# Modulated transformer block with three token-mixing branches and a squared-ReLU MLP

A Trainium2 kernel in raw Bass, and a series of changes to it. Each change is traced through the code, then its result is given.

The sync queue streams weight chunks into the four slots of `raw`; ACT copies each chunk that is to be split to a high part in `whi` or `whi2`, DVE subtracts to make the low part in `wlo` or `wlo2`, and `pe` multiplies with both parts into the `main` banks. A `Phase` object per stage turns a chunk or block number into semaphore counts: `hi_made` and `lo_made` count splits, while `w_used` and `blk_done` tell ACT that `pe` has left a slot. The "ada" phase makes eight panels of modulation sums, which ACT copies to `am` and `pe` turns into columns of `side`. Later phases form the token-mixing branches, the output projection, a normalisation and the "mlp" loop over `f` and `i`, with "mlp" chunk 0 already split at the end of "out". In most phases ACT and DVE run one chunk ahead, which is why the calls read `split(name, it, k + 1)`.

## The inputs

The reference program's inputs, by name, type and shape:

~~~text
x: float32 [1, 256, 2048]
c: float32 [1, 2048]
ctx: float32 [1, 256, 2048]
c_ctx: float32 [2048]
w_ada: float32 [1, 2048, 12288]
b_ada: float32 [1, 12288]
w_in: float32 [1, 2048, 13824]
hgrn_lb: float32 [1, 2, 1024]
hgrn_norm: float32 [1, 1024]
pool_w: float32 [1, 4, 256, 256]
pool_scale: float32 [1, 1024]
attn_sink: float32 [1, 8]
w_branch: float32 [1, 3, 1024, 2048]
w_out: float32 [1, 2048, 2048]
ln1_g: float32 [1, 2048]
ln1_b: float32 [1, 2048]
w_ff1: float32 [1, 2048, 8192]
w_ff2: float32 [1, 8192, 2048]
ln2_g: float32 [1, 2048]
ln2_b: float32 [1, 2048]
~~~

## The kernel

This version passes the check below. Parts that the changes do not touch are left out, as marked.

~~~python
from contextlib import ExitStack
import numpy as np
import concourse.bass as bass
from concourse import mybir
F32 = mybir.dt.float32
F32R = mybir.dt.float32r
U8 = mybir.dt.uint8
ALU = mybir.AluOpType
ACT = mybir.ActivationFunctionType
AX = mybir.AxisListType.X
P = 128
D = 2048
T = 256
C = 256
KT = D // P
PW = 512
CK = 4
HEADS = 8
HD = 128
GRID_W = 64
ALPHA = 2.0 ** 0.25
LN_EPS = 1e-5
RMS_EPS = 1e-6
SCALE = HD ** -0.5
NEG = -1e30
WINDOWS = (2, 4, 8, 16)
LEVELS = (128, 64, 32, 16, 8, 4, 2, 1, 0)
PAN_AQ, PAN_AI, PAN_AG, PAN_AF, PAN_B, PAN_CQ, PAN_CKV, PAN_GATE = 0, 2, 4, 6, 10, 12, 14, 15
V_C, V_CC, V_BADA, V_NORM, V_PSC, V_L1G, V_L1B, V_L2G, V_L2B, V_SINK, NV = (
    0, 16, 32, 128, 136, 144, 160, 176, 192, 208, 216)
K_ID, K_TRI, K_COS, K_SIN, K_SEL, NK = 0, 128, 384, 640, 896, 898
PAIRED = "sa" * 4
GATED = ("sa" * 4 + "ss") * 2
BRANCHES = (0, 2, 1)
PHASES = [
# ... lines 36 to 45 left out
class Phase:
    former = None
    def __init__(self, name, n, body, panels, before):
        self.name, self.n, self.body, self.panels = name, n, body, panels
        (self.r0, self.c0, self.a0, self.g0, self.u0, self.f0) = before
        self.at = [l for l, kind in enumerate(body) if kind == "s"] + [len(body)]
        self.ns = body.count("s")
        self.na = body.count("a")
        self.blocks = sum(b for _, b, _ in panels)
        self.u = sum(c - 1 for c, _, _ in panels)
        self.f = {e: sum(b for _, b, x in panels if x == e) for e in "AV"}
    def after(self):
        n = self.n
        return (self.r0 + n * len(self.body), self.c0 + n * self.ns, self.a0 + n * self.na,
                self.g0 + n * self.blocks, self.u0 + n * self.u, {e: self.f0[e] + n * self.f[e] for e in "AV"})
    def raw(self, it, local):
        return (self.r0 + local) % 4, it * (4 * len(self.body)) + 16 * ((self.r0 + local) // 4 + 1)
    def parity(self, s):
        return (self.c0 + s) % 2
    def split_count(self, it, s):
        return it * self.ns + (self.c0 + s + 1)
    def blocks_before(self, it, panel):
        return it * self.blocks + (self.g0 + sum(b for _, b, _ in self.panels[:panel]))
    def released(self, it, s):
        s -= 2
        end, used = 0, 0
        for p, (n, _, _) in enumerate(self.panels):
            if s < end:
                break
            if s < end + n - 1:
                return "w_used", it * self.u + (self.u0 + used + s - end + 1)
            end += n
            used += n - 1
            if s == end - 1:
                return "blk_done", self.blocks_before(it, p + 1)
        return "blk_done", self.blocks_before(it, 0)
    def bank_free(self, it, panel, b):
        n = {e: self.f0[e] + sum(k for _, k, x in self.panels[:panel] if x == e) for e in "AV"}
        who = self.panels[panel - 1][2]
        if isinstance(it, int) and it + panel == 0:
            who = self.former
        return who, it * self.f[who] + (n[who] - 4 + b + 1)
def phases():
    out, before, former = {}, (0, 0, 0, 0, 0, {"A": 0, "V": 0}), None
    for name, n, body, panels in PHASES:
        out[name] = Phase(name, n, body, panels, before)
        out[name].former = former
        before, former = out[name].after(), panels[-1][2]
    return out
PH = phases()
KINDS = "".join(body * n for _, n, body, _ in PHASES)
def reuse_needs(ph, its, local):
    split, sums = [], []
    for it in its:
        before = KINDS[:max(0, ph.r0 + it * len(ph.body) + local - 3)]
        split.append(before.count("s") - it * ph.ns)
        sums.append(before.count("a") - it * ph.na)
    former = {KINDS[max(0, ph.r0 + it * len(ph.body) + local - 4)] for it in its}
    return max(split), max(sums), former
def build(nc, vecs, cst, rcnt, masks, xT, w_ada, w_in, pool_w, w_br, w_out, w_f1, w_f2, outT):
    with ExitStack() as ctx:
        KB = 1024
        SIZE = 222 * KB + 512
        arena = ctx.enter_context(nc.sbuf_tensor("arena", [P, SIZE // 4], F32))
        base = (nc.sbuf_base - SIZE) // 32 * 32
        def at(name, shape, off, dt=F32):
            return nc.alloc_sbuf_tensor_at(name, shape, dt, offset=base + int(off))
        raw = at("raw", [P, 4, CK, PW], 0)
        whi = at("whi", [P, 2, CK, PW], 32 * KB, F32R)
        wlo = at("wlo", [P, 2, CK, PW], 48 * KB, F32R)
        whi2 = at("whi2", [P, 2, CK, PW], 64 * KB, F32R)
        wlo2 = at("wlo2", [P, 2, CK, PW], 80 * KB, F32R)
        hL = at("hL", [P, KT, 2, T], 64 * KB, F32R)
        acc = at("acc", [P, KT, T], 64 * KB)
        hC = at("hC", [P, KT, 2, C], 96 * KB, F32R)
        mk_in = at("mk_in", [P, 7, P], 96 * KB)
        q_t = at("q_t", [P, HEADS, T], 96 * KB)
        ya = at("ya", [P, HEADS, T], 104 * KB)
        cq = at("cq", [P, HEADS, T], 112 * KB)
        xb = at("xb", [P, HEADS, T], 120 * KB)
        pw_sb = at("pw_sb", [P, 8, 256], 96 * KB)
        rc_sb = at("rc_sb", [P, 4, T], 104 * KB)
        ax = at("ax", [P, KT, T], 96 * KB)
        res = at("res", [P, KT, T], 112 * KB)
# ... lines 130 to 138 left out
        st = at("st", [P, 2 * HEADS, HD], 176 * KB)
        sR = at("sR", [P, KT, P], 176 * KB, F32R)
        ak = at("ak", [P, 2, C + T], 184 * KB)
        av = at("av", [P, 4, 256], 188 * KB)
# ... lines 143 to 178 left out
        main = ctx.enter_context(nc.psum_tensor("main", [P, 4, 512], F32))
        side = ctx.enter_context(nc.psum_tensor("side", [P, 4, 512], F32))
        ADA_PS = 448
        def sem(name):
            return ctx.enter_context(nc.semaphore(name))
        raw_full = [sem(f"raw_full{i}") for i in range(4)]
        hi_made, lo_made, ada_used = sem("hi_made"), sem("lo_made"), sem("ada_used")
        released = {"w_used": sem("w_used"), "blk_done": sem("blk_done")}
        w_used, blk_done = released["w_used"], released["blk_done"]
        freed = {"A": sem("freed_by_act"), "V": sem("freed_by_dve")}
        (cst_in, x_in, pool_ld, ax_ld, stored, silu_sig, silu_in, silu_hi, silu_lo, mods_ps, h_tmp, h_hi, h_lo,
# ... lines 190 to 198 left out
            "pool_y m_done m_lo ax_in mean_ps mu_in cen_done sq_done var_ps rstd_in h2_tmp h2_hi "
            "h2_lo acc_zero hid_lo passed res_done y_out cleared").split())
        def wait(eng, semaphore, value):
            eng.wait_ge(semaphore, value)
            if not isinstance(value, int):
                eng.sem_inc(passed, 1)
        def head_blocks(t, g, h):
            return t[:, bass.ts(g, 4)].rearrange("p e (n a h) -> p (e n) a h", a=2, h=h)
        def level_blocks(t, h):
            return t.rearrange("p e (n a h) -> p (e n) a h", a=2, h=h)
        def branch_phase(j, h):
            return ("gates", h + 2 * j) if j < 2 else ("last", h)
        def split_place(name, s):
            if name == "ada" and s < 32 and s % 4 >= 2:
                return whi2[:, s % 2], wlo2[:, s % 2]
            par = PH[name].parity(s)
            return whi[:, par], wlo[:, par]
        def keys_of(unit):
            return slice(384, 512) if unit % 2 == 0 else slice(256, 384)
        block = ctx.enter_context(nc.Block())
        @block.sync
        def _(sp):
            def load(name, it, local, src, its=None):
                ph = PH[name]
                split, sums, former = reuse_needs(ph, its or (it,), local)
                slot, _ = ph.raw(0, local)
                first = its[0] if its else it
                if "s" in former and first * ph.ns + split > 0:
                    wait(sp, lo_made, it * ph.ns + split)
                if "a" in former:
                    wait(sp, ada_used, it * ph.na + sums)
                sp.dma_start(raw[:, slot].rearrange("p a b -> p (a b)"), src).then_inc(raw_full[slot], 16)
            for n in range(32):
                load("ada", 0, n, w_ada[n])
            for n, panel in enumerate((PAN_AI, PAN_AI + 1, PAN_CKV)):
                for k in range(4):
                    load("vals", 0, 8 * n + 2 * k, w_in[4 * panel + k])
                    load("vals", 0, 8 * n + 2 * k + 1, w_ada[32 + 4 * n + k])
            def forget(i, its):
                for k in range(4):
                    load("forget", i, 2 * k, w_in[i * 4 + (4 * PAN_AF + k)], its)
                    load("forget", i, 2 * k + 1, w_ada[i * 4 + (44 + k)], its)
# ... lines 241 to 254 left out
            for j, branch in enumerate(BRANCHES):
                name, step, offset, its = ("gates", 2, 2 * j, (2 * j, 2 * j + 1)) if j < 2 else ("last", 1, 0, (0, 1))
                with sp.Fori(0, 2) as h:
                    it = h + offset
                    for p in range(2):
                        first = 10 * p if j < 2 else 6 * p
                        for k in range(4):
                            load(name, it, first + step * k,
                                 w_in[h * 8 + (4 * (PAN_GATE + 4 * branch + p) + k)], its)
                            if j < 2:
                                load(name, it, first + 2 * k + 1, w_ada[h * 8 + (64 + 16 * j + 4 * p + k)], its)
                        for k in range(2):
                            load(name, it, first + 4 * step + k, w_br[h * 4 + (8 * branch + 2 * p + k)], its)
            with sp.Fori(0, 4) as i:
                for k in range(4):
                    load("out", i, k, w_out[i * 4 + k], range(4))
            with sp.Fori(0, 4) as f:
                for half, w in enumerate((w_f1, w_f2)):
                    with sp.Fori(0, 4) as i:
                        for k in range(4):
                            load("mlp", f * 8 + i + 4 * half, k, w[f * 16 + i * 4 + k], range(32))
        @block.scalar
        def _(act):
            A = nc.scalar.activation
            drain = nc.scalar.drain
            def split(name, it, s):
                ph = PH[name]
                slot, full = ph.raw(it, ph.at[s])
                wait(act, raw_full[slot], full)
                ahead = 2 if name == "ada" and s < 32 else 0
                if name != "ada" or s >= 4:
                    which, count = ph.released(it, s - ahead)
                    wait(act, released[which], count)
                nc.scalar.copy(split_place(name, s)[0], raw[:, slot]).then_inc(hi_made, 1)
            def blk(name, it, panel, b):
                wait(act, blk_done, PH[name].blocks_before(it, panel) + (b + 1))
            act.dma_start(vv[:], vecs).then_inc(cst_in, 16)
            act.dma_start(cs[:], cst).then_inc(cst_in, 16)
            act.dma_start(mk_in[:].rearrange("p a b -> p (a b)"), masks).then_inc(cst_in, 16)
            act.dma_start(xin[:].rearrange("p k v t -> p (k v t)"), xT).then_inc(x_in, 16)
            wait(act, cst_in, 48)
            A(sm[:].rearrange("p v k -> p (v k)"), vv[:, V_C:V_C + 2 * KT], ACT.Sigmoid).then_inc(silu_sig, 1)
            wait(act, silu_in, 1)
            nc.scalar.copy(sR[:, :, 0:2], sm[:].rearrange("p v k -> p k v")).then_inc(silu_hi, 1)
            split("ada", 0, 0)
            def sums_out(t):
                blk("ada", 0, t, 0)
                if t >= 2:
                    wait(act, am_used, t - 1)
                nc.scalar.copy(am[0:4, t % 2], main[0:4, t % 4]).then_inc(freed["A"], 1)
            for n in range(32):
                split("ada", 0, n + 1)
                if n % 4 == 1 and n > 4:
                    sums_out(n // 4 - 1)
            sums_out(7)
            for t in range(3):
                for k in range(4):
                    split("vals", 0, 4 * t + k + 1)
                    if t == 0 and k == 0:
                        for kt in range(KT):
                            wait(act, h_tmp, kt + 1)
                            nc.scalar.copy(hC[:, kt, 0], ht[:, kt % 2, 0])
                            nc.scalar.copy(hL[:, kt, 0], ht[:, kt % 2, 1]).then_inc(h_hi, 1)
                for b in range(4):
                    blk("vals", 0, t, b)
                    if t < 2:
                        dst = (vc, vl)[b // 2][:, b % 2, PW * t:PW * (t + 1)]
                    elif b < 2:
                        dst = ak[:, b]
                    else:
                        dst = av[:, 2 * (b - 2):2 * (b - 1)].rearrange("p a n -> p (a n)")
                    nc.scalar.copy(dst, main[:, b]).then_inc(freed["A"], 1)
            def key_copy(it):
                wait(act, key_tr, it + 1)
                nc.scalar.copy(kcT[:], side[:, 0:2].rearrange("p a b -> p (a b)")).then_inc(key_cp, 1)
            def state_copy(it):
                wait(act, st_ps, it + 1)
                nc.scalar.copy(st[:, bass.ts(it, 4)].rearrange("p a b -> p (a b)"), side[:, 2]).then_inc(st_cp, 1)
            def gate_log(it, b):
                L = zLs[b % 2]
                drain()
                A(L[:], z4[:, b], ACT.Abs)
                drain()
                A(L[:], L[:], ACT.Exp, scale=-1.0)
                drain()
                A(L[:], L[:], ACT.Ln, bias=1.0).then_inc(z_log, 1)
            def gate_keys(it, b):
                wait(act, z_arg, it * 4 + (b + 1))
                A(kk[:, it * 4 + b], zm[:, C:], ACT.Exp, scale=-1.0)
                A(kc[:, b], zLs[b % 2][:, 0:C], ACT.Exp).then_inc(key_in, 1)
            def logits_out(it):
                drain()
                for b in range(4):
                    blk("forget", it, 0, b)
                    nc.scalar.copy(z4[:, b], main[:, b]).then_inc(freed["A"], 1)
            nc.scalar.preload_act_table_set("natural_log_exp_and_others")
            def forget(it, second):
                for k in range(4):
                    split("forget", it, k + 1)
                    if second and k == 0:
                        key_copy(it - 2)
                    if second and k == 1:
                        state_copy(it - 2)
                    if k:
                        gate_keys(it - 1, k - 1)
                    gate_log(it - 1, k)
                gate_keys(it - 1, 3)
                logits_out(it)
# ... lines 363 to 368 left out
            for k in range(8):
# ... lines 370 to 378 left out
                if k == 3:
                    for b in range(4):
                        blk("query", 0, 0, b)
                        nc.scalar.copy(q_t[:, b], main[:, b, 0:T]).then_inc(freed["A"], 1)
                if k == 5:
                    key_copy(3)
                if k == 6:
                    state_copy(3)
            def inverse_rms(i):
                wait(act, o_ms, i + 1)
                A(lv[1][:, 1].rearrange("p e t -> p (e t)"), side[:, 0:2].rearrange("p a b -> p (a b)"),
                  ACT.Ln, scale=1.0 / HD, bias=RMS_EPS)
                drain()
                A(lv[1][:, 1], lv[1][:, 1], ACT.Exp, scale=-0.5).then_inc(o_rs, 1)
            def swap(h):
                g4 = cq[:, 4 * h:4 * h + 4]
                drain()
                nc.scalar.copy(qs[0:64], g4[64:128])
                nc.scalar.copy(qs[64:128], g4[0:64])
                nc.scalar.copy(ks[0:64, 0], ak[64:128, h, C:])
                nc.scalar.copy(ks[64:128, 0], ak[0:64, h, C:]).then_inc(at_sw, 1)
            for i in range(2):
                for k in range(12):
# ... lines 402 to 416 left out
                    if k % 4 == 3 and k < 8:
                        for b in range(4):
                            blk("mix", i, k // 4, b)
                            if k == 3:
                                A(ya[:, i * 4 + b], main[:, b, 0:T], ACT.Sigmoid).then_inc(gs_sig, 1)
                            else:
                                nc.scalar.copy(cq[:, i * 4 + b], main[:, b, 0:T]).then_inc(freed["A"], 1)
            wait(act, vg_in, 2)
            swap(0)
            def gates(j, h, between):
                name, it = branch_phase(j, h)
                for k in range(12):
                    split(name, it, k + 1)
                    between(k)
                    if k in (3, 9):
                        p = k // 6
                        for b in range(4):
                            blk(name, it, 2 * p, b)
                            A(sg[:, b], main[:, b, 0:T], ACT.Sigmoid).then_inc(freed["A"], 1)
            for h in range(2):
                def attend(k):
# ... lines 438 to 446 left out
                    if 5 <= k <= 11 and k % 2 == 1:
                        e = (k - 5) // 2
                        wait(act, at_o, h * 4 + (e + 1))
                        nc.scalar.copy(cq[:, h * 4 + e], side[:, 3, 0:T]).then_inc(at_y, 1)
                    u = k - 3
                    if 0 <= u < 8:
# ... lines 453 to 466 left out
            for b in range(8):
                wait(act, pool_ps, b // 2 * 2 + 2 if b < 6 else b + 1)
                A(xb[:, b], side[:, (b % 7) // 2, (b % 7) % 2 * T:(b % 7) % 2 * T + T], ACT.Identity,
                  scale=vv[:, V_PSC + b:V_PSC + b + 1]).then_inc(pool_y, 1)
            act.dma_start(ax[:], xT.rearrange("p (k v t) -> p k v t", v=2, t=T)[:, :, 1]).then_inc(ax_ld, 16)
            with act.Fori(0, 2) as h:
                def residual(k):
                    if k == 5:
                        wait(act, ax_ld, 16)
                        nc.scalar.mul(ax[:, bass.ts(h, 8)], ax[:, bass.ts(h, 8)], ALPHA).then_inc(ax_in, 1)
# ... lines 477 to 479 left out
                    split("out", i, k + 1)
            def norm(n):
                nc.scalar.preload_act_table_set("natural_log_exp_and_others")
                wait(act, mean_ps, n + 1)
                A(mu[:], side[:, 0, 0:T], ACT.Copy, scale=1.0 / D).then_inc(mu_in, 1)
                for q in range(4):
                    wait(act, cen_done, 4 * n + q + 1)
                    A(sqb[:, 4 * q:4 * q + 4], res[:, 4 * q:4 * q + 4], ACT.Square).then_inc(sq_done, 1)
                wait(act, var_ps, n + 1)
                A(rstd[:], side[:, 1, 0:T], ACT.Ln, scale=1.0 / D, bias=LN_EPS)
                drain()
                A(rstd[:], rstd[:], ACT.Exp, scale=-0.5).then_inc(rstd_in, 1)
            split("mlp", 0, 1)
            norm(0)
            for q in range(4):
                if q == 3:
                    split("mlp", 0, 2)
                wait(act, h2_tmp, q + 1)
                for k in range(4 * q, 4 * q + 4):
                    last = A(h2[:, k, 0], res[:, k], ACT.Identity, scale=mods2[:, 2 * KT + k:2 * KT + k + 1],
                             bias=mods2[:, KT + k:KT + k + 1])
                last.then_inc(h2_hi, 1)
                for k in range(4 * q, 4 * q + 4):
                    A(ax[:, k], res[:, k], ACT.Identity, scale=vv[:, V_L1G + k:V_L1G + k + 1],
                      bias=vv[:, V_L1B + k:V_L1B + k + 1])
            def mlp(f, last):
                if isinstance(f, int) and f == 0:
                    for k in (2, 3):
                        split("mlp", 0, k + 1)
                with act.Fori(1 if isinstance(f, int) and f == 0 else 0, 4) as i:
                    for k in range(4):
                        split("mlp", f * 8 + i, k + 1)
                with act.Fori(0, 3) as i:
                    for k in range(4):
                        split("mlp", f * 8 + i + 4, k + 1)
                for k in range(3 if last else 4):
                    split("mlp", f * 8 + 7, k + 1)
            mlp(0, False)
            with act.Fori(1, 3) as f:
                mlp(f, False)
            mlp(3, True)
            norm(1)
            for q in range(4):
                wait(act, y_out, q + 1)
                act.dma_start(outT[:, 4 * q:4 * q + 4], acc[:, 4 * q:4 * q + 4]).then_inc(stored, 16)
            wait(act, stored, 64)
        @block.gpsimd
        def _(pool):
            pool.wait_ge(cst_in, 48)
            nc.gpsimd.tensor_copy(mk[:], mk_in[:])
            nc.gpsimd.memset(sR[:].rearrange("p k n -> p (k n)").bitcast(F32), 0.0).then_inc(cleared, 1)
            TT = nc.gpsimd.tensor_tensor
            drain = nc.gpsimd.drain
            def two_parts(out, src, count):
                one = ones[:, 0:1] if len(src.shape) == 2 else ones[:, 0:1].unsqueeze(2)
                one = one.to_broadcast(list(src.shape))
                TT(out[0], src, one, ALU.mult)
                drain()
                TT(out[1], src, out[0].bitcast(F32), ALU.subtract).then_inc(count, 1)
            def level_args(i, k):
                h = LEVELS[k]
                f, w = head_blocks(lf, i, h), head_blocks(lf, i + 2, h)
                q, key = level_blocks(lv[k % 2][:, 0], h), level_blocks(lv[k % 2][:, 1], h)
                shape = [P, q.shape[1], h]
                f_mid = f[:, :, 0, h - 1:h].to_broadcast(shape)
                w_mid = w[:, :, 1, 0:1].to_broadcast(shape)
                TT(q[:, :, 1], f[:, :, 1], f_mid, ALU.subtract)
                TT(q[:, :, 0], w[:, :, 0], w_mid, ALU.subtract)
                TT(key[:, :, 0], f_mid, f[:, :, 0], ALU.subtract)
                TT(key[:, :, 1], w_mid, w[:, :, 1], ALU.subtract).then_inc(lv_arg, 1)
            pool.wait_ge(st_cp, 4)
            for i in range(2):
# ... lines 552 to 578 left out
            def group_values(h):
                nc.gpsimd.tensor_copy(avg[:], av[:, :, HD * h:HD * (h + 1)]).then_inc(at_v, 1)
# ... lines 581 to 623 left out
            with pool.Fori(0, 4) as f:
                with pool.Fori(0, 4) as i:
                    for b in range(4):
                        drain()
                        wait(pool, freed["V"], f * 32 + i * 4 + (PH["mlp"].f0["V"] + b + 1))
                        TT(sqb[:, b], sqb[:, b], sqb[:, b], ALU.mult)
                        drain()
                        two_parts([hid[:, i * 4 + b, n] for n in range(2)], sqb[:, b], hid_lo)
        @block.vector
        def _(dve):
            TT, TS, STT = nc.vector.tensor_tensor, nc.vector.tensor_scalar, nc.vector.scalar_tensor_tensor
            drain = nc.vector.drain
            def split(name, it, s):
                ph = PH[name]
                dve.wait_ge(hi_made, ph.split_count(it, s))
                slot = ph.raw(0, ph.at[s])[0]
                hi, lo = split_place(name, s)
                TT(lo, raw[:, slot], hi.bitcast(F32), ALU.subtract).then_inc(lo_made, 1)
            def blk(name, it, panel, b):
                dve.wait_ge(blk_done, PH[name].blocks_before(it, panel) + (b + 1))
            def ada_sum(name, it, local, n, k):
                slot, full = PH[name].raw(it, local)
                wait(dve, raw_full[slot], full)
                if k == 0:
                    dve.wait_ge(asum_ps, n + 1)
                for j in range(CK):
                    s = sm[:, 0, k * CK + j:k * CK + j + 1]
                    if k == 0 and j == 0:
                        last = TS(asum[:], raw[:, slot, j], s, None, ALU.mult)
                    else:
                        drain()
                        last = STT(asum[:], raw[:, slot, j], s, asum[:], ALU.mult, ALU.add)
                last.then_inc(ada_used, 1)
            nc.vector.memset(ones[:], 1.0)
# ... lines 658 to 661 left out
            dve.wait_ge(silu_hi, 1)
            TT(sR[:, :, 2:4], sm[:].rearrange("p v k -> p k v"), sR[:, :, 0:2].bitcast(F32),
               ALU.subtract).then_inc(silu_lo, 1)
            for s in range(33):
                split("ada", 0, s)
            def modulate():
# ... lines 668 to 673 left out
                dve.wait_ge(x_in, 16)
                def lo(k):
                    dve.wait_ge(h_hi, k + 1)
                    TT(hC[:, k, 1], ht[:, k % 2, 0], hC[:, k, 0].bitcast(F32), ALU.subtract)
                    TT(hL[:, k, 1], ht[:, k % 2, 1], hL[:, k, 0].bitcast(F32), ALU.subtract).then_inc(h_lo, 1)
                for k in range(KT):
                    if k >= 2:
# ... lines 681 to 692 left out
            def gate_block(it, b, backward):
# ... lines 694 to 715 left out
                if backward:
                    nc.vector.tensor_copy(dst, back)
                TT(L[:, 0:C], L[:, 0:C], zm[:, 0:C], ALU.subtract).then_inc(z_arg, 1)
            def forget(it, backward):
                for k in range(4):
                    split("forget", it, k + 1)
                    ada_sum("forget", it, 2 * k + 1, it + 3, k)
                    if backward is not None:
                        gate_block(it - 1, k, backward)
# ... lines 725 to 734 left out
            for b in range(4):
                blk("query", 0, 1, b)
                nc.vector.tensor_copy(q_t[:, 4 + b], main[:, b, 0:T]).then_inc(freed["V"], 1)
            def level_operands(i, k):
                h = LEVELS[k]
# ... lines 740 to 765 left out
            def outputs(i):
                wait(dve, o_rs, i + 1)
                t = lv[1][:, 1].rearrange("p e t -> p (e t)")
                TT(t, t, side[:, 2:4].rearrange("p a b -> p (a b)"), ALU.mult)
                drain()
                for e in range(4):
                    last = STT(ya[:, i * 4 + e], lv[1][:, 1, e], vv[:, i * 4 + (V_NORM + e):i * 4 + (V_NORM + e + 1)],
                               ya[:, i * 4 + e], ALU.mult, ALU.mult)
                last.then_inc(y_done, 1)
            for i in range(2):
                for k in range(12):
# ... lines 777 to 798 left out
                    if k == 11:
                        for b in range(4):
                            blk("mix", i, 2, b)
                            nc.vector.tensor_copy(xb[:, i * 4 + b], main[:, b, 0:T]).then_inc(freed["V"], 1)
            def gates(j, h, between):
                name, it = branch_phase(j, h)
                for k in range(12):
# ... lines 806 to 810 left out
                    if q == 5:
                        for b in range(4):
                            blk(name, it, 2 * p + 1, b)
                            dst = mT[:, h * 8 + (4 * p + b)]
                            if j == 0:
                                dve.wait_ge(freed["A"], it * 8 + (PH[name].f0["A"] + 4 * p + b + 1))
                                TT(dst, sg[:, b], main[:, b, 0:T], ALU.mult).then_inc(freed["V"], 1)
                            else:
                                dve.sem_inc(passed, 1)
                                drain()
                                dve.wait_ge(freed["A"], it * 8 + (PH[name].f0["A"] + 4 * p + b + 1))
                                TT(gz[:, b % 2], sg[:, b], main[:, b, 0:T], ALU.mult).then_inc(freed["V"], 1)
                                drain()
                                last = TT(dst, dst, gz[:, b % 2], ALU.add)
# ... lines 825 to 879 left out
            def norm(n, then):
                dve.wait_ge(mu_in, n + 1)
                for q in range(4):
                    r4 = res[:, 4 * q:4 * q + 4]
                    TT(r4, r4, mu[:].unsqueeze(1).to_broadcast([P, 4, T]), ALU.subtract).then_inc(cen_done, 1)
                dve.wait_ge(rstd_in, n + 1)
                for q in range(4):
                    r4 = res[:, 4 * q:4 * q + 4]
                    drain()
                    last = TT(r4, r4, rstd[:].unsqueeze(1).to_broadcast([P, 4, T]), ALU.mult)
                    then(q, last)
            def to_mlp(q, last):
                last.then_inc(h2_tmp, 1)
                drain()
                for n in range(4):
                    k = 4 * q + n
                    TS(h4[:, n], res[:, k], mods2[:, 2 * KT + k:2 * KT + k + 1], mods2[:, KT + k:KT + k + 1],
                       ALU.mult, ALU.add)
                drain()
                dve.wait_ge(h2_hi, q + 1)
                rows = slice(4 * q, 4 * q + 4)
                TT(h2[:, rows, 1], h4[:], h2[:, rows, 0].bitcast(F32), ALU.subtract).then_inc(h2_lo, 1)
                if q == 2:
                    split("mlp", 0, 2)
            split("mlp", 0, 1)
            norm(0, to_mlp)
            dve.wait_ge(acc_zero, 1)
            def mlp(f, last):
                def first(i, chunks=range(4)):
                    for k in chunks:
                        split("mlp", f * 8 + i, k + 1)
                    for b in range(4):
                        dve.wait_ge(hid_lo, f * 16 + i * 4 + (b + 1))
                        blk("mlp", f * 8 + i, 0, b)
                        nc.vector.tensor_scalar_max(sqb[:, b], main[:, b, 0:T], 0.0).then_inc(freed["V"], 1)
                if isinstance(f, int) and f == 0:
                    first(0, (2, 3))
                with dve.Fori(1 if isinstance(f, int) and f == 0 else 0, 4) as i:
                    first(i)
                def second(i, n):
                    for k in range(n):
                        split("mlp", f * 8 + i + 4, k + 1)
                    for b in range(4):
                        dst = acc[:, i * 4 + b]
                        drain()
                        blk("mlp", f * 8 + i + 4, 0, b)
                        TT(dst, dst, main[:, b, 0:T], ALU.add).then_inc(freed["V"], 1)
                with dve.Fori(0, 3) as i:
                    second(i, 4)
                second(3, 3 if last else 4)
            mlp(0, False)
            with dve.Fori(1, 3) as f:
                mlp(f, False)
            mlp(3, True)
            drain()
            for k in range(KT):
                STT(res[:, k], acc[:, k], mods2[:, 3 * KT + k:3 * KT + k + 1], ax[:, k],
                    ALU.mult, ALU.add).then_inc(res_done, 1)
            drain()
            def to_out(q, last):
                drain()
                for k in range(4 * q, 4 * q + 4):
                    last = TS(acc[:, k], res[:, k], vv[:, V_L2G + k:V_L2G + k + 1], vv[:, V_L2B + k:V_L2B + k + 1],
                              ALU.mult, ALU.add)
                last.then_inc(y_out, 1)
            norm(1, to_out)
        @block.tensor
        def _(pe):
            mm = nc.tensor.matmul
            def bank(name, it, panel, b):
                ph = PH[name]
                who, count = ph.bank_free(it, panel, b)
                pe.wait_ge(freed[who], count)
            def weights(name, it, s):
                ph = PH[name]
                pe.wait_ge(lo_made, ph.split_count(it, s))
                return ph.parity(s)
            def three(out, w_hi, w_lo, x_hi, x_lo, start, stop, skip=False):
                mm(out, w_hi, x_hi, start=start, stop=False, skip_group_check=skip)
                mm(out, w_hi, x_lo, start=False, stop=False, skip_group_check=skip)
                return mm(out, w_lo, x_hi, start=False, stop=stop, skip_group_check=skip)
            def panel(name, it, n, first, x, with_ctx=False, ready=None, between=lambda k: None):
                chunks = PH[name].panels[n][0]
                for k in range(chunks):
# ... lines 964 to 966 left out
                    for b in range(4):
                        if k == 0:
                            bank(name, it, n, b)
                        for j in range(CK):
                            kt = k * CK + j
                            w_hi, w_lo = (w[:, par, j, P * b:P * (b + 1)] for w in (whi, wlo))
                            start, stop = kt == 0, kt == chunks * CK - 1
                            if with_ctx:
                                mm(main[:, b, 0:C], w_hi, hC[:, kt, 0], start=start, stop=False)
                                mm(main[:, b, 0:C], w_hi, hC[:, kt, 1], start=False, stop=False)
                                mm(main[:, b, 0:C], w_lo, hC[:, kt, 0], start=False, stop=stop)
                                last = three(main[:, b, C:], w_hi, w_lo, hL[:, kt, 0], hL[:, kt, 1],
                                             False, stop, skip=True)
                            else:
                                last = three(main[:, b, 0:T], w_hi, w_lo, x[:, kt, 0], x[:, kt, 1], start, stop)
                        if k == chunks - 1:
                            last.then_inc(blk_done, 1)
                    if k < chunks - 1:
                        last.then_inc(w_used, 1)
                    between(k)
            def turn(t):
                pe.wait_ge(freed["A"], t + 1)
                for b in range(4):
                    last = mm(side[:, 0, (4 * t + b) * 2:(4 * t + b) * 2 + 2], am[0:4, t % 2, P * b:P * (b + 1)],
                              cs[0:4, K_SEL:K_SEL + 2], start=True, stop=True)
                return last
            pe.wait_ge(silu_lo, 1)
            for t in range(8):
                for k in range(4):
                    weights("ada", 0, 4 * t + k)
                    hi, lo = split_place("ada", 4 * t + k)
                    if k == 0 and t >= 4:
                        bank("ada", 0, t, 0)
                    for j in range(CK):
                        kt = k * CK + j
                        mm(main[:, t % 4], sR[:, kt], hi[:, j], start=kt == 0, stop=False)
                        last = mm(main[:, t % 4], sR[:, kt], lo[:, j], start=False, stop=kt == KT - 1)
                    if k < 3:
                        last.then_inc(w_used, 1)
                last.then_inc(blk_done, 1)
                if t:
                    turn(t - 1).then_inc(am_used, 1)
            turn(7).then_inc(mods_ps, 1)
            def ada_turn(n):
                pe.wait_ge(ada_used, n * 4 + 4)
                for b in range(4):
                    last = mm(side[:, 3, bass.ds(n * 4 + (ADA_PS + b), 1)], asum[:, P * b:P * (b + 1)],
                              ones[:, 0:1], start=True, stop=True)
                last.then_inc(asum_ps, 1)
            mm(side[0:1, 3, 511:512], ones[:, 0:1], ones[:, 0:1], start=True, stop=True).then_inc(asum_ps, 1)
            def inputs_ready(k):
                pe.wait_ge(h_lo, 4 * k + 4)
            for t in range(2):
                for k in range(4):
                    par = weights("vals", 0, 4 * t + k)
                    inputs_ready(k)
                    for b in range(4):
# ... lines 1024 to 1066 left out
            def keys_turned(it):
                pe.wait_ge(key_in, it * 4 + 4)
                for n in range(8):
                    last = nc.tensor.transpose(side[:, n // 4, P * (n % 4):P * (n % 4 + 1)],
                                               kc[:, n // 2, P * (n % 2):P * (n % 2 + 1)], cs[:, K_ID:K_ID + P])
                last.then_inc(key_tr, 1)
            def states(it):
                pe.wait_ge(key_cp, it + 1)
                for b in range(4):
                    head = HEADS_OF(it, b)
                    for tile in range(2):
                        last = mm(side[:, 2, HD * b:HD * (b + 1)], kcT[:, C * b + P * tile:C * b + P * (tile + 1)],
                                  vc[:, tile, head], start=tile == 0, stop=tile == 1)
                last.then_inc(st_ps, 1)
            def HEADS_OF(it, b):
                return bass.ds((it % 2) * PW + HD * b, HD)
            def forget(it, second):
                def between(k):
                    if k == 0:
                        ada_turn(it + 2)
                        if second:
                            states(it - 2)
                    if k == 3 and not (isinstance(it, int) and it == 0):
                        keys_turned(it - 1)
                panel("forget", it, 0, 0, None, with_ctx=True, between=between)
# ... lines 1092 to 1095 left out
            def query(k):
                if k == 0:
                    ada_turn(6)
                    states(2)
                if k == 4:
                    keys_turned(3)
                if k == 5:
                    states(3)
# ... lines 1104 to 1106 left out
            def level(i, k):
                h = LEVELS[k]
                pe.wait_ge(lv_op, i * 9 + (k + 1))
                if k:
                    pe.wait_ge(lv_cp, i * 9 + k)
                for tile in range(2):
                    other = 1 - tile if h == 128 else tile
                    for e in range(4):
                        last = mm(side[:, tile, P * e:P * (e + 1)], lv[k % 2][:, 1, e, P * tile:P * (tile + 1)],
                                  lv[k % 2][:, 0, e, P * other:P * (other + 1)], start=True, stop=True)
                last.then_inc(lv_sc, 1)
# ... lines 1118 to 1130 left out
                def beside(k):
                    if 1 <= k < 10:
                        level(i, k - 1)
                    if k == 10:
                        outputs(i)
                    if k == 11:
                        pe.wait_ge(o_sq, i + 1)
                        for n in range(2):
                            last = mm(side[:, n], ones[:], lv[1][:, 0].rearrange("p e t -> p (e t)")[:, PW * n:PW * (n + 1)],
                                      start=True, stop=True)
                        last.then_inc(o_ms, 1)
# ... lines 1142 to 1147 left out
                    def after(k):
                        between(6 * p + 4 + k)
                        if k == 1 and j < 2:
                            if j == 0:
                                pe.wait_ge(at_y, h * 4 + (1 + 3 * p))
                            ada_turn(h * 2 + (8 + 4 * j + p))
# ... lines 1154 to 1200 left out
            def sums(b, src, start, stop):
                return mm(side[:, b, 0:T], ones[:], src, start=start, stop=stop)
            def squares(n):
                for k in range(KT):
                    if k % 4 == 0:
                        pe.wait_ge(sq_done, 4 * n + k // 4 + 1)
                    last = sums(1, sqb[:, k], k == 0, k == KT - 1)
                last.then_inc(var_ps, 1)
            pe.wait_ge(zero_set, 1)
            sums(0, mu[:], True, False)
            with pe.Fori(0, 4) as i:
                panel("out", i, 0, 0, mR, ready=lambda k: pe.wait_ge(m_lo, k + 1))
                for b in range(4):
                    pe.wait_ge(freed["V"], i * 4 + (PH["out"].f0["V"] + b + 1))
                    sums(0, res[:, i * 4 + b], False, False)
            sums(0, mu[:], False, True).then_inc(mean_ps, 1)
            squares(0)
            with pe.Fori(0, 4) as f:
                with pe.Fori(0, 4) as i:
                    panel("mlp", f * 8 + i, 0, 0, h2, ready=lambda k: pe.wait_ge(h2_lo, k + 1))
                with pe.Fori(0, 4) as i:
                    panel("mlp", f * 8 + i + 4, 0, 0, hid, ready=lambda k: pe.wait_ge(hid_lo, f * 16 + (4 * k + 8)))
            for k in range(KT):
                pe.wait_ge(res_done, k + 1)
# ... lines 1225 to 1247 left out
def chunks(w):
    K, N = w.shape
    w = w.reshape(K // (CK * P), CK, P, N // PW, PW).transpose(3, 0, 2, 1, 4)
    return np.ascontiguousarray(w).reshape(-1, P, CK * PW)
def columns(v):
    return v.reshape(-1, P).T
def kernel(**inputs):
# ... lines 1255 to 1275 left out
    args = [nc.dram_tensor(k, v.shape, mybir.dt.from_np(v.dtype), kind="ExternalInput").ap()
            for k, v in arrays.items()]
    args.append(nc.dram_tensor("out_0", (P, KT, T), F32, kind="ExternalOutput").ap())
# ... lines 1279 to 1283 left out
~~~

## The check

Each version is built for the chip and then run in the instruction-level simulator with its race detector on. The run must end, and the outputs must be finite and agree with the reference within bounds. A version can fail by a data race (a PSUM bank conflict among them), a semaphore race, a deadlock, NaN or inf, wrong values, a read of memory that it has not written, or a refusal by the build. The simulator fills memory that was never written with NaN and refuses most reads of bytes that still belong to an earlier tile.

## Change 1, to the kernel above

~~~diff
--- before.py
+++ after.py
@@ -113,8 +113,6 @@
         raw = at("raw", [P, 4, CK, PW], 0)
         whi = at("whi", [P, 2, CK, PW], 32 * KB, F32R)
         wlo = at("wlo", [P, 2, CK, PW], 48 * KB, F32R)
-        whi2 = at("whi2", [P, 2, CK, PW], 64 * KB, F32R)
-        wlo2 = at("wlo2", [P, 2, CK, PW], 80 * KB, F32R)
         hL = at("hL", [P, KT, 2, T], 64 * KB, F32R)
         acc = at("acc", [P, KT, T], 64 * KB)
         hC = at("hC", [P, KT, 2, C], 96 * KB, F32R)
@@ -208,11 +206,6 @@
             return t.rearrange("p e (n a h) -> p (e n) a h", a=2, h=h)
         def branch_phase(j, h):
             return ("gates", h + 2 * j) if j < 2 else ("last", h)
-        def split_place(name, s):
-            if name == "ada" and s < 32 and s % 4 >= 2:
-                return whi2[:, s % 2], wlo2[:, s % 2]
-            par = PH[name].parity(s)
-            return whi[:, par], wlo[:, par]
         def keys_of(unit):
             return slice(384, 512) if unit % 2 == 0 else slice(256, 384)
         block = ctx.enter_context(nc.Block())
@@ -281,11 +274,10 @@
                 ph = PH[name]
                 slot, full = ph.raw(it, ph.at[s])
                 wait(act, raw_full[slot], full)
-                ahead = 2 if name == "ada" and s < 32 else 0
-                if name != "ada" or s >= 4:
-                    which, count = ph.released(it, s - ahead)
+                if name != "ada" or s >= 2:
+                    which, count = ph.released(it, s)
                     wait(act, released[which], count)
-                nc.scalar.copy(split_place(name, s)[0], raw[:, slot]).then_inc(hi_made, 1)
+                nc.scalar.copy(whi[:, ph.parity(s)], raw[:, slot]).then_inc(hi_made, 1)
             def blk(name, it, panel, b):
                 wait(act, blk_done, PH[name].blocks_before(it, panel) + (b + 1))
             act.dma_start(vv[:], vecs).then_inc(cst_in, 16)
@@ -489,11 +481,8 @@
                 A(rstd[:], side[:, 1, 0:T], ACT.Ln, scale=1.0 / D, bias=LN_EPS)
                 drain()
                 A(rstd[:], rstd[:], ACT.Exp, scale=-0.5).then_inc(rstd_in, 1)
-            split("mlp", 0, 1)
             norm(0)
             for q in range(4):
-                if q == 3:
-                    split("mlp", 0, 2)
                 wait(act, h2_tmp, q + 1)
                 for k in range(4 * q, 4 * q + 4):
                     last = A(h2[:, k, 0], res[:, k], ACT.Identity, scale=mods2[:, 2 * KT + k:2 * KT + k + 1],
@@ -503,10 +492,7 @@
                     A(ax[:, k], res[:, k], ACT.Identity, scale=vv[:, V_L1G + k:V_L1G + k + 1],
                       bias=vv[:, V_L1B + k:V_L1B + k + 1])
             def mlp(f, last):
-                if isinstance(f, int) and f == 0:
-                    for k in (2, 3):
-                        split("mlp", 0, k + 1)
-                with act.Fori(1 if isinstance(f, int) and f == 0 else 0, 4) as i:
+                with act.Fori(0, 4) as i:
                     for k in range(4):
                         split("mlp", f * 8 + i, k + 1)
                 with act.Fori(0, 3) as i:
@@ -514,8 +500,7 @@
                         split("mlp", f * 8 + i + 4, k + 1)
                 for k in range(3 if last else 4):
                     split("mlp", f * 8 + 7, k + 1)
-            mlp(0, False)
-            with act.Fori(1, 3) as f:
+            with act.Fori(0, 3) as f:
                 mlp(f, False)
             mlp(3, True)
             norm(1)
@@ -636,9 +621,8 @@
             def split(name, it, s):
                 ph = PH[name]
                 dve.wait_ge(hi_made, ph.split_count(it, s))
-                slot = ph.raw(0, ph.at[s])[0]
-                hi, lo = split_place(name, s)
-                TT(lo, raw[:, slot], hi.bitcast(F32), ALU.subtract).then_inc(lo_made, 1)
+                slot, par = ph.raw(0, ph.at[s])[0], ph.parity(s)
+                TT(wlo[:, par], raw[:, slot], whi[:, par].bitcast(F32), ALU.subtract).then_inc(lo_made, 1)
             def blk(name, it, panel, b):
                 dve.wait_ge(blk_done, PH[name].blocks_before(it, panel) + (b + 1))
             def ada_sum(name, it, local, n, k):
@@ -899,23 +883,16 @@
                 dve.wait_ge(h2_hi, q + 1)
                 rows = slice(4 * q, 4 * q + 4)
                 TT(h2[:, rows, 1], h4[:], h2[:, rows, 0].bitcast(F32), ALU.subtract).then_inc(h2_lo, 1)
-                if q == 2:
-                    split("mlp", 0, 2)
-            split("mlp", 0, 1)
             norm(0, to_mlp)
             dve.wait_ge(acc_zero, 1)
             def mlp(f, last):
-                def first(i, chunks=range(4)):
-                    for k in chunks:
+                with dve.Fori(0, 4) as i:
+                    for k in range(4):
                         split("mlp", f * 8 + i, k + 1)
                     for b in range(4):
                         dve.wait_ge(hid_lo, f * 16 + i * 4 + (b + 1))
                         blk("mlp", f * 8 + i, 0, b)
                         nc.vector.tensor_scalar_max(sqb[:, b], main[:, b, 0:T], 0.0).then_inc(freed["V"], 1)
-                if isinstance(f, int) and f == 0:
-                    first(0, (2, 3))
-                with dve.Fori(1 if isinstance(f, int) and f == 0 else 0, 4) as i:
-                    first(i)
                 def second(i, n):
                     for k in range(n):
                         split("mlp", f * 8 + i + 4, k + 1)
@@ -927,8 +904,7 @@
                 with dve.Fori(0, 3) as i:
                     second(i, 4)
                 second(3, 3 if last else 4)
-            mlp(0, False)
-            with dve.Fori(1, 3) as f:
+            with dve.Fori(0, 3) as f:
                 mlp(f, False)
             mlp(3, True)
             drain()
@@ -993,14 +969,13 @@
             pe.wait_ge(silu_lo, 1)
             for t in range(8):
                 for k in range(4):
-                    weights("ada", 0, 4 * t + k)
-                    hi, lo = split_place("ada", 4 * t + k)
+                    par = weights("ada", 0, 4 * t + k)
                     if k == 0 and t >= 4:
                         bank("ada", 0, t, 0)
                     for j in range(CK):
                         kt = k * CK + j
-                        mm(main[:, t % 4], sR[:, kt], hi[:, j], start=kt == 0, stop=False)
-                        last = mm(main[:, t % 4], sR[:, kt], lo[:, j], start=False, stop=kt == KT - 1)
+                        mm(main[:, t % 4], sR[:, kt], whi[:, par, j], start=kt == 0, stop=False)
+                        last = mm(main[:, t % 4], sR[:, kt], wlo[:, par, j], start=False, stop=kt == KT - 1)
                     if k < 3:
                         last.then_inc(w_used, 1)
                 last.then_inc(blk_done, 1)
~~~

This change removes `whi2` and `wlo2`, so every "ada" chunk is split into the two slots of `whi` and `wlo`, and it drops the early "mlp" splits and the peeled first `mlp` pass. Two things are to be checked: whether `released(it, s)` keeps each "ada" split off a slot `pe` still reads, and whether ACT and DVE split every "mlp" chunk once, in the same order.

`pe` runs the "ada" phase as eight panels of four chunks. Chunks now alternate over two slots, so split s overwrites chunk s - 2. `released(it, s)` begins with `s -= 2` and returns a `w_used` count for positions 0 to 2 of a panel and a `blk_done` count for position 3. Split 2 waits for `w_used` 1, split 5 for `blk_done` 1, split 6 for `w_used` 4. `pe` raises these on the `wlo` matmul that ends chunks 0, 3 and 4. The Trainium skill's TensorE page states that matmuls complete in program order, so all reads of the slot are over. `pe` had also waited for `lo_made`, so DVE has left the slot too. The closer wait does not block either: for t up to 6, split 4t+6, the last before `sums_out(t)`, waits for chunk 4t+4, ahead of which `pe` needs no copy later than that of sum t-1; split 32, the last before `sums_out(7)`, waits for chunk 30, ahead of which `pe` needs no copy later than that of sum 5.

The last `split("out", i, k + 1)` makes "mlp" chunk 0. ACT then splits 16 + 12 + 4 chunks in each pass `f`, and one fewer in the last: 3 * 32 + 31 = 127. DVE's loops and `second(3, 3 if last else 4)` make the same 127 calls in the same ascending order. Every `hi_made` count therefore names the chunk DVE subtracts, and no wait in `norm(0)` needs one of them.

Verdict: it passes the check.

Result: the version passed the check.

## Change 2, on top of change 1

~~~diff
--- before.py
+++ after.py
@@ -289,16 +289,13 @@
             wait(act, silu_in, 1)
             nc.scalar.copy(sR[:, :, 0:2], sm[:].rearrange("p v k -> p k v")).then_inc(silu_hi, 1)
             split("ada", 0, 0)
-            def sums_out(t):
+            for t in range(8):
+                for k in range(4):
+                    split("ada", 0, 4 * t + k + 1)
                 blk("ada", 0, t, 0)
                 if t >= 2:
                     wait(act, am_used, t - 1)
                 nc.scalar.copy(am[0:4, t % 2], main[0:4, t % 4]).then_inc(freed["A"], 1)
-            for n in range(32):
-                split("ada", 0, n + 1)
-                if n % 4 == 1 and n > 4:
-                    sums_out(n // 4 - 1)
-            sums_out(7)
             for t in range(3):
                 for k in range(4):
                     split("vals", 0, 4 * t + k + 1)
@@ -481,8 +478,11 @@
                 A(rstd[:], side[:, 1, 0:T], ACT.Ln, scale=1.0 / D, bias=LN_EPS)
                 drain()
                 A(rstd[:], rstd[:], ACT.Exp, scale=-0.5).then_inc(rstd_in, 1)
+            split("mlp", 0, 1)
             norm(0)
             for q in range(4):
+                if q == 3:
+                    split("mlp", 0, 2)
                 wait(act, h2_tmp, q + 1)
                 for k in range(4 * q, 4 * q + 4):
                     last = A(h2[:, k, 0], res[:, k], ACT.Identity, scale=mods2[:, 2 * KT + k:2 * KT + k + 1],
~~~

This change copies each "ada" sum to `am` right after the splits through the next panel's first chunk, and adds two "mlp" `split` calls on ACT around `norm(0)`. Two things are to be checked: whether the `blk_done` and `am_used` waits can be met by the splits already issued, and whether ACT's "mlp" splits match in number and order the `hi_made` counts DVE awaits.

Turn `t` issues splits through 4t+4 before `blk("ada", 0, t, 0)`. Panel t reads chunks 4t to 4t+3, and of `pe` split 4t+4 awaits only the end of chunk 4t+2. `pe` runs `turn(t - 2)`, which brings `am_used` to t-1, ahead of panel t. Both waits can be met.

ACT now calls `split("mlp", 0, 1)` and, at `q == 3`, `split("mlp", 0, 2)`. Its loop `with act.Fori(0, 4) as i:` still splits chunks 1 to 4 at f = 0, i = 0. Both copies of chunk 2 write the same `whi` slot and wait for the same `w_used` count, u0 + 1, which the first copy already found. After the first copy ACT meets DVE only at `wait(act, h2_tmp, q + 1)` for 4. DVE's fourth `h2_tmp` rests on `h2_hi` 3, raised before that copy, and no `drain()` follows it. The second write is unordered against the first: a data race.

A second fault is that `hi_made` runs two ahead, so ACT's repeat of chunk 1 releases DVE's subtraction of chunk 3. The repeat of chunk 2 is ACT's very next copy, while DVE subtracts chunks 1 and 2 before chunk 3, so the unordered write is met first.

Verdict: it fails with a data race.

Result: the version failed with a data race.

~~~text
RaceCondition: Single-core race (core 0)
WRITE(whi_50) without proper synchronization with prior op WRITE(whi_50) which is Activation instruction #547, but this WRITE is only synchronized with Activation instructions through #542.
Prior Instruction I-2600 : ACT TensorCopy wait:S[w_used]>=130 out=[dt.float32r@whi_50_set:[[4096, 128], [1, 2048]]] in=[dt.float32@raw_49_set+4096:[[8192, 128], [1, 2048]]]  update:S[hi_made]++1
Current Instruction I-2645 : ACT TensorCopy out=[dt.float32r@whi_50_set:[[4096, 128], [1, 2048]]] in=[dt.float32@raw_49_set+4096:[[8192, 128], [1, 2048]]]  update:S[hi_made]++1
~~~

## Change 3, to the kernel above

~~~diff
--- before.py
+++ after.py
@@ -297,16 +297,13 @@
             wait(act, silu_in, 1)
             nc.scalar.copy(sR[:, :, 0:2], sm[:].rearrange("p v k -> p k v")).then_inc(silu_hi, 1)
             split("ada", 0, 0)
-            def sums_out(t):
+            for t in range(8):
+                for k in range(4):
+                    split("ada", 0, 4 * t + k + 1)
                 blk("ada", 0, t, 0)
                 if t >= 2:
                     wait(act, am_used, t - 1)
                 nc.scalar.copy(am[0:4, t % 2], main[0:4, t % 4]).then_inc(freed["A"], 1)
-            for n in range(32):
-                split("ada", 0, n + 1)
-                if n % 4 == 1 and n > 4:
-                    sums_out(n // 4 - 1)
-            sums_out(7)
             for t in range(3):
                 for k in range(4):
                     split("vals", 0, 4 * t + k + 1)
~~~

This change moves each "ada" sum's copy into `am` to directly after four splits, while "ada" chunks still alternate between `whi`/`wlo` and `whi2`/`wlo2`. Two things are to be checked: whether the `blk_done` and `am_used` waits can be met by `pe` from the chunks split so far, and whether the counts from `released(it, s - ahead)` still guard each reused slot in the new order.

In turn `t` ACT issues splits 4t+1 to 4t+4, then `blk("ada", 0, t, 0)`. Panel t reads chunks 4t to 4t+3, all split by then. For t = 2, split 12 uses `ahead` 2 and waits for chunk 8, `w_used` 7, the first increment of panel 2. `pe` gets there after `turn(0)`, which needs `freed["A"]` 1 from ACT's turn 0. It raises `blk_done` 3 before `turn(1)`. From t = 4 on, `bank("ada", 0, t, 0)` asks for t-3 copies, and t are done. The wait `am_used` t-1 is raised by `turn(t - 2)`, which `pe` runs before panel t and which read the `am` slot now overwritten. Both waits are met.

`split_place` sends s % 4 = 0, 1 to `whi` and 2, 3 to `whi2`, four distinct slots, so split s replaces chunk s - 4. `released(it, s - ahead)` subtracts 2 and then 2 more: split 4 waits for `w_used` 1, split 7 for `blk_done` 1, the ends of chunks 0 and 3. Split 32 has `ahead` 0 and waits for chunk 30, beyond chunk 28, the last one in its slot. ACT's split order is unchanged, so DVE's `hi_made` counts still match. `hL` overlays `whi2` and `wlo2`, but ACT writes it after `split("vals", 0, 1)`, which waits until every "ada" panel is done.

Verdict: it passes the check.

Result: the version passed the check.
